# A change to a kernel

A Trainium2 kernel in raw Bass. Each change is traced through the code before it is run; then its result is given, and at the end why.

## The inputs

From the reference program:

~~~python
D_MODEL = 1024
BATCH = 1
SEQ = 256
DEPTH = 2
DEC_BATCH = 1
DEC_SEQ = 512
PAST_LEN = 128
N_MEM = 256
HY_WIDTH = 512
HY_CONV = 3
HY_EMB = 33
HY_BANDS = (HY_EMB - 1) // 2
HY_ORDER = 64
HY_DECAY_TARGET = 1e-2
HY_FAST_PCT = 0.3
HY_SLOW_PCT = 1.5
SSM_WIDTH = 512
SSM_HEAD_DIM = 64
SSM_HEADS = SSM_WIDTH // SSM_HEAD_DIM
SSM_GROUPS = 2
SSM_STATE = 128
SSM_CONV = 5
SSM_CHUNK = 128
BC_WIDTH = SSM_GROUPS * SSM_STATE
XBC_WIDTH = SSM_WIDTH + 2 * BC_WIDTH
MIX_WIDTH = HY_WIDTH + SSM_WIDTH
IN_WIDTH = 3 * HY_WIDTH + SSM_WIDTH + XBC_WIDTH + 2 * SSM_HEADS
XA_HEADS = 4
XA_HEAD_DIM = D_MODEL // XA_HEADS
D_FF = 4 * D_MODEL
EPS = 1e-5
kernel_name = "hyena_ssd_parallel_encoder"
f32 = jnp.float32
~~~

The reference program's inputs, by name, type and shape:

~~~text
x_prompt: float32 [1, 256, 1024]
x_sample: float32 [1, 512, 1024]
mem_prompt: float32 [1, 256, 1024]
mem_sample: float32 [1, 256, 1024]
norm_mix: float32 [2, 1024]
w_in: float32 [2, 1024, 3088]
hy_conv_w: float32 [2, 3, 1536]
hy_conv_b: float32 [2, 1536]
hy_fw1: float32 [2, 33, 64]
hy_fb1: float32 [2, 64]
hy_fw2: float32 [2, 64, 64]
hy_fb2: float32 [2, 64]
hy_fw3: float32 [2, 64, 1024]
hy_fb3: float32 [2, 1024]
hy_sin_freq: float32 [2, 64]
hy_bias: float32 [2, 512]
hy_norm: float32 [2, 512]
ssm_conv_w: float32 [2, 5, 1024]
ssm_conv_b: float32 [2, 1024]
ssm_dt_bias: float32 [2, 2, 8]
ssm_A_log: float32 [2, 2, 8]
ssm_D: float32 [2, 8]
ssm_norm: float32 [2, 512]
w_out: float32 [2, 1024, 1024]
norm_xattn: float32 [2, 1024]
norm_mem: float32 [2, 1024]
w_q: float32 [2, 1024, 1024]
w_kv: float32 [2, 1024, 2048]
w_o: float32 [2, 1024, 1024]
norm_mlp: float32 [2, 1024]
w_up: float32 [2, 1024, 4096]
w_down: float32 [2, 4096, 1024]
norm_final: float32 [1024]
~~~

## The kernel

This version passes the check below. Parts that the changes do not touch are left out, as marked.

~~~python
from contextlib import ExitStack
import numpy as np
import concourse.bass as bass
from concourse import mybir
F32 = mybir.dt.float32
F32R = mybir.dt.float32r
ALU = mybir.AluOpType
ACT = mybir.ActivationFunctionType
AX = mybir.AxisListType
P = 128
DEPTH = 2
D = 1024
KT = D // P
LP, LS = 256, 512
T = LP + LS
TT = T // P
NMEM = 256
M2 = 2 * NMEM
HY = 512
SSM = 512
# ... lines 21 to 28 left out
SEGS = ((0, LP), (LP, T))
C_IN, C_GATE, C_OUT, C_V0, C_K, C_V1, C_Q, C_O, C_MLP = 0, 20, 24, 32, 36, 44, 48, 56, 64
CH = C_MLP + 16 * QUARTERS
# ... lines 32 to 39 stand in the diff
                  ("scw", 40), ("scb", 8), ("hbias", 4), ("hnorm", 4), ("snorm", 4), ("fb1", 1),
                  ("fb2", 1), ("freq", 1), ("dtb", 16), ("alog", 16), ("D", 8), ("fw1", 64), ("fw2", 64),
# ... lines 42 to 52 left out
for _ in range(3):
    _m, _e = np.frexp(_rest)
    _part = float(np.ldexp(np.round(_m * 2 ** 9) / 2 ** 9, _e)) if len(PI_PARTS) < 2 else float(np.float32(_rest))
# ... lines 56 to 62 stand in the diff
    def link(self, ins):
        ins.then_inc(self.sem, 1)
        self.n += 1
        self.eng.wait_ge(self.sem, self.base + self.n)
def build_trunk(nc, xT, memT, wstream, dft, fw3, params, consts, yT):
    ctx = ExitStack()
    with ctx:
        def sem(name):
            return ctx.enter_context(nc.semaphore(name))
        BASE = 16512
        TB = 4 * KT * T
        oX, oA, oB = BASE, BASE + TB, BASE + 3 * TB
# ... lines 75 to 78 left out
        def place(name, shape, off, dt=F32):
            return nc.alloc_sbuf_tensor_at(name, shape, dt, offset=off)
        def small(name, shape, dt=F32):
# ... lines 82 to 95 left out
        rbc = small("rbc", [P, T])
        acc = small("acc", [P, T + 6])
        sq = small("sq", [P, T + 6])
        rmem_bc = small("rmem_bc", [P, M2])
        stat = small("stat", [P, 4, 8])
# ... lines 101 to 107 left out
        zf = place("zf", [P, 4, T], oB)
        x0f = place("x0f", [P, 4, T], oB + 12288)
        ysum = place("ysum", [P, TT, SSM], oB + 24576)
# ... lines 111 to 117 left out
        ztok = place("ztok", [P, TT, HY], oE + 24576)
        ring = place("ring", [P, 2, D], oRING)
        hpm = place("hpm", [P, TT, 2, HY], oA)
        spec = place("spec", [P, 6, 2, HY], oA + 24576)
        fw3s = place("fw3s", [P, D], oA + 24576 + 16384)
        fw3d = place("fw3d", [P, 2, HY], oA + 24576 + 20480)
        xtok = place("xtok", [P, TT, SSM], oE + 12288)
        btok = place("btok", [P, TT, GROUPS, P], oE)
        hst = place("hst", [P, 2, SSM], oHI)
        xw = [place(f"xw{i}", [P, SSM], oHI + 4096 + 2048 * i) for i in range(2)]
# ... lines 128 to 134 stand in the diff
        dte = dtw[:, 1, :]
        m_hi, m_lo = place("m_hi", [P, KT, M2], oE, F32R), place("m_lo", [P, KT, M2], oE + 16384, F32R)
        mraw = place("mraw", [P, 2, M2], oE + 32768)
        kf = place("kf", [P, KT, M2], oA)
# ... lines 139 to 144 left out
        hidf = [place(f"hidf{i}", [P, T], oE + 6144 + 3072 * i) for i in range(2)]
        outs = place("outs", [P, KT, T], oB)
# ... lines 147 to 152 stand in the diff
        G = [ctx.enter_context(nc.psum_tensor(f"G{i}", [P, 1024], F32)) for i in range(2)]
        M = [ctx.enter_context(nc.psum_tensor(f"M{i}", [P, 1024], F32)) for i in range(2)]
        MB = [M[0][:, 0:512], M[0][:, 512:1024], M[1][:, 0:512], M[1][:, 512:1024]]
        GB = [G[0][:, 0:512], G[0][:, 512:1024], G[1][:, 0:512], G[1][:, 512:1024]]
        def c_(name, a=0, b=P):
            o = CONST[name]
            return cst[:, o + a:o + b]
        def par_(name, i=0, n=1, rows=P):
            o = PAR[name] + i
            return par[0:rows, o:o + n]
        ident = c_("ident")
# ... lines 164 to 166 left out
        ring_in = [sem(f"ring_in{i}") for i in range(2)]
        mem_in = [sem(f"mem_in{i}") for i in range(2)]
        fw3_in, out_done = sem("fw3_in"), sem("out_done")
# ... lines 170 to 173 left out
        v_step = sem("vector_step")
# ... lines 175 to 182 left out
        conv_x, silu_d = sem("conv_for_silu"), sem("silu_done")
        gate_ev, gate_raw = sem("gate_evacuated"), sem("gate_copied")
# ... lines 185 to 190 stand in the diff
        nyq_mm, alt_r = sem("nyquist"), sem("tiles_summed")
        inv_mm, yh_r, yh_s, yh_a = sem("inverse_dft"), sem("hyena_y"), sem("hyena_square"), sem("hyena_acc")
        yh_n, yh_hi, y_rdy = sem("hyena_scaled"), sem("hyena_hi"), sem("mixer_ready")
        x_t, x_c = sem("xs_turned"), sem("xs_copied")
        cum_in, cum_mm, cum_c, cum_e = sem("dA_ready"), sem("cum_product"), sem("cum_copied"), sem("cum_exp")
        ssd_mm, cb_c, ssd_d, ssd_e, ssd_w, ssd_y = (sem(n) for n in (
# ... lines 197 to 204 stand in the diff
            "scores", "score_max", "prob_exp", "prob_ready", "prob_turned", "prob_copied", "o_product", "o_hi", "o_ready"))
# ... lines 206 to 210 left out
        def gate_bank(t):
            return GB[t] if t < 4 else MB[t - 2]
        def tr_bank(i):
            return (GB[0], GB[1], MB[3])[i]
        STEPS = ((0, 2, 3), (1, 5, 4), (0, 3, 4), (1, 4, 3), (0, 4, 5), (1, 3, 2), (0, 0, 1), (1, 1, 0))
# ... lines 216 to 226 stand in the diff
            return L * per_layer + 16 * (n // 2 + 1)
        block = ctx.enter_context(nc.Block())
        @block.sync
        def _(sp):
            sp.dma_start(cst[:, :], consts).then_inc(s_cst, 16)
            sp.dma_start(mem_all[:, :, :], memT.rearrange("(k p) t -> p k t", p=P)).then_inc(s_mem0, 16)
            for i in range(AHEAD):
                sp.dma_start(raw[:, i, :], wstream[i]).then_inc(raw_in[i], 16)
# ... lines 235 to 237 left out
            sp.dma_start(par[:, :], params[0]).then_inc(s_par, 16)
            def chunks(L, first, number):
                with sp.Fori(0, number // AHEAD) as i:
                    for s in range(AHEAD):
                        c = L * CH + i * AHEAD + (first + s)
                        sp.wait_ge(hi_done, c * 2 + 2)
                        sp.dma_start(raw[:, s, :], wstream[c + AHEAD]).then_inc(raw_in[s], 16)
            with sp.Fori(0, DEPTH) as L:
                sp.dma_start(ring[0:33, 0, 0:T], dft[N_FEAT][0:33, 0:T]).then_inc(ring_in[0], 16)
                chunks(L, 0, C_OUT)
# ... lines 248 to 263 stand in the diff
                    sp.wait_ge(hi_done, c * 2 + 2)
                    sp.dma_start(raw[:, k % AHEAD, :], wstream[c + AHEAD]).then_inc(raw_in[k % AHEAD], 16)
                    if k < 2:
                        sp.wait_ge(y_rdy, L * 8 + 4)
                    else:
                        sp.wait_ge(m_lod, L * KT + k - 1)
                    sp.dma_start(mraw[:, k % 2, :], memT[k * P:(k + 1) * P, :]).then_inc(mem_in[k % 2], 16)
                chunks(L, C_V0, CH - C_V0)
                sp.wait_ge(xg_mix, L * KT + 2 * KT)
                sp.dma_start(par[:, :], params[L + 1]).then_inc(s_par, 16)
            for k in range(KT):
                sp.wait_ge(out_r, k + 1)
                sp.dma_start(yT[k * P:(k + 1) * P, :], outs[:, k, :]).then_inc(out_done, 16)
            sp.wait_ge(out_done, KT * 16)
        @block.gpsimd
        def _(pool):
            for c in range(DEPTH * CH):
                for h in range(2):
                    part = slice(h * 512, (h + 1) * 512)
# ... lines 283 to 286 left out
        def _(act):
            def split(s, c=None):
                for h in range(2):
                    part = slice(h * 512, (h + 1) * 512)
# ... lines 291 to 294 left out
            def high_part(L, c):
                s = (c + 2) % AHEAD
                act.wait_ge(raw_in[s], L * (CH // AHEAD * 16) + 16 * ((c + 2) // AHEAD + 1))
                split(s, L * CH + c)
# ... lines 299 to 320 left out
            with act.Fori(0, DEPTH) as L:
# ... lines 322 to 324 left out
                for j in range(20):
# ... lines 326 to 332 left out
                    if j < 8:
                        dst = xsf[:, j, :] if j < 4 else bcf[:, j - 4, :]
# ... lines 335 to 360 left out
                def copy_z(t):
                    act.wait_ge(z_t, L * TT + t + 1)
                    act.activation(ztok[:, t, :], MB[t % 2], ACT.Copy).then_inc(z_c, 1)
# ... lines 364 to 367 left out
                act.wait_ge(chunk_used, L * CH + (C_GATE + 4))
                act.wait_ge(ssd_y, L * 12 + 12)
                for t in (4, 5, 0, 1):
                    act.activation(gate[:, t, :], gate_bank(t), ACT.Silu,
                                   scale=rcol[:, t:t + 1]).then_inc(gate_ev, 1)
# ... lines 373 to 378 left out
                act.wait_ge(x_t, L * 9 + 9)
# ... lines 380 to 416 stand in the diff
                    act.activation(A_hi[:, 4 + j, :], zf[:, j, :], ACT.Copy).then_inc(yh_hi, 1)
                for m in range(KT):
                    high_part(L, C_OUT + m)
                    gained(m, (psum_free, L * TILES + (T_OUT + m + 3)), B_hi, par_("g_xa", m), L * 24 + m)
                    act.wait_ge(mem_in[m % 2], L * 64 + 16 * (m // 2 + 1))
                    act.activation(m_hi[:, m, :], mraw[:, m % 2, :], ACT.Copy, scale=par_("g_mem", m)).then_inc(m_hid, 1)
                for m in range(16):
                    high_part(L, C_V0 + m)
                    if m in (3, 15):
                        h = m // 15
                        for t in range(4):
                            act.activation(vt[:, t, h * 512:(h + 1) * 512], MB[t], ACT.Copy,
                                           scale=rmem[:, t:t + 1]).then_inc(v_ev, 1)
                def exps(h):
                    for i in range(3):
# ... lines 432 to 434 left out
                        for t in (2 * i, 2 * i + 1):
                            act.activation(prob[h % 2][:, t, :], sc_bank(t), ACT.Exp, bias=stat[:, 2, t:t + 1],
                                           scale=1.0 / 16.0, accum_out=stat[:, 3, t:t + 1]).then_inc(p_exp, 1)
# ... lines 438 to 523 left out
        def _(pe):
# ... lines 525 to 567 left out
            with pe.Fori(0, DEPTH) as L:
# ... lines 569 to 615 left out
                pe.wait_ge(x_c, L * 9 + 4)
# ... lines 617 to 619 left out
                for d in range(2):
                    mm(MB[2][:, d * 48:(d + 1) * 48], c_(("upper", "lower")[d]), dA[:, d, :, :], start=True, stop=True)
                mm(MB[3][:, 0:96], c_("ones"), dA[:, :, :, :], start=True, stop=True).then_inc(cum_mm, 1)
                for n in range(TT * GROUPS):
                    project(8 + n, None, (lambda: diag(pe, L, n - 2)) if n >= 2 else None)
# ... lines 625 to 631 stand in the diff
                    if t >= 2:
                        pe.wait_ge(z_c, L * TT + (t - 1))
                    for j in range(4):
                        last = turn(MB[t % 2][:, j * P:(j + 1) * P], zf[:, j, t * P:(t + 1) * P], ident)
                    last.then_inc(z_t, 1)
                pe.wait_ge(psum_free, L * TILES + 20 + 2)
# ... lines 638 to 668 left out
                pe.wait_ge(fw3_r, L * 2 + 2)
                for i, t in enumerate((2, 3, 4, 5, 0, 1)):
                    if i == 0:
                        pe.wait_ge(gate_raw, L * 2 + 2)
                    elif i == 1:
                        pe.wait_ge(gate_ev, L * TT + 4)
# ... lines 675 to 682 stand in the diff
                        d, _, t = STEPS[s - 1]
                        pe.wait_ge(h_up, L * 8 + s)
                        if s >= 2:
                            pe.wait_ge(off_f, L * 8 + (s - 1))
                        for g in range(GROUPS):
                            last = mm(O_BANK[:, g * 256:(g + 1) * 256], bcf[:, 2 + g, t * P:(t + 1) * P],
                                      hst[:, d, g * 256:(g + 1) * 256], start=True, stop=True)
                        last.then_inc(off_mm, 1)
                    if s < NS:
                        pe.wait_ge(xw_r, L * 8 + (s + 1))
                        if s == 0:
                            pe.wait_ge(x_c, L * 9 + 9)
                        for g in range(GROUPS):
# ... lines 696 to 792 stand in the diff
                tile(*first[1], None, None, SEGS, (4, 8))
                with pe.Fori(1, KT // 2) as i:
                    for s in range(2):
                        tile(L * CH + i * 2 + (C_OUT + s), s, L * TILES + i * 2 + (T_OUT + s), s, xa)
# ... lines 797 to 881 left out
        def _(dve):
# ... lines 883 to 939 left out
            with dve.Fori(0, DEPTH) as L:
# ... lines 941 to 947 left out
                def conv(j, i, taps, w, bias, dst, unpadded=None):
# ... lines 949 to 953 left out
                    n, first = T + 2, 2 - taps // 2
                    link(ts(dst[:, 0:n], p[:, first:first + n], w(0), bias, ALU.mult, ALU.add))
                    for k in range(1, taps):
# ... lines 957 to 961 left out
                        ins = stt(out=dst[:, 0:n], in0=p[:, first + k:first + k + n], scalar=w(k), in1=dst[:, 0:n],
# ... lines 963 to 977 left out
                def project(j):
# ... lines 979 to 989 left out
                    if n < 8 and n % 2:
                        z = zf[:, n // 2, :]
                        link(tt(z[:, 0:LP], tap[0][:, 0:LP], tap[1][:, 0:LP], ALU.mult))
                        tt(z[:, LP:T], tap[0][:, LP + 2:T + 2], tap[1][:, LP + 2:T + 2], ALU.mult).then_inc(z_rdy, 1)
                        dve.wait_ge(z_rdy, L * 4 + (n // 2 + 1))
# ... lines 995 to 1001 stand in the diff
                tt(dtf[0:16, :], M[0][0:16, 256:1024], rbc[0:16, :], ALU.mult).then_inc(dt_f, 1)
# ... lines 1003 to 1006 left out
                for d in range(2):
                    tt(x4[:, d, :, :], MB[0][:, 0:96].rearrange("p (c d h) -> p c d h", c=TT, d=2)[:, :, d, :],
                       par_("dtb", 8 * d, 8).rearrange("p (c h) -> p c h", c=1).to_broadcast([P, TT, HEADS]),
                       ALU.add).then_inc(dt_mm, 1)
# ... lines 1011 to 1028 left out
                for d in range(2):
                    ins = tt(dA[:, d, :, :], dt_[:, d, :, :],
# ... lines 1031 to 1064 left out
                def take(n):
# ... lines 1066 to 1070 left out
                    tt(y, y, MB[1][:, 0:256], ALU.add).then_inc(ssd_yf, 1)
                for n in range(12):
                    project(8 + n)
                    diffs(n)
                    if n:
# ... lines 1076 to 1081 stand in the diff
                dve.wait_ge(cum_e, L * 3 + 3)
                link(tt(flat(wst), flat(wst), flat(dt_), ALU.mult))
                def heads(a):
                    return a.rearrange("p (h c) -> p h c", h=HEADS)
                def weighted(s):
                    d, t, _ = STEPS[s]
                    if s == 0:
                        dve.wait_ge(chunk_used, L * CH + (C_GATE + 4))
                    tt(heads(xw[s % 2][:, :]), heads(xtok[:, t, :]), over(wst[:, d, t, :], HEADS, 64),
                       ALU.mult).then_inc(xw_r, 1)
                def update(s):
# ... lines 1093 to 1113 stand in the diff
                    n = N_WIN + i // 2
                    dve.wait_ge(f_mm, L * 8 + (3 + i))
                    dve.wait_ge(ring_in[n % 2], ring_value(L, n))
                    win = ring[:, n % 2, (i % 2) * HY:(i % 2 + 1) * HY]
                    ins = tt(hpm[:, t, :, :], G[1 - i % 2][:, :].rearrange("p (a b) -> p a b", a=2),
# ... lines 1119 to 1126 stand in the diff
                link(tt(sq[:, 0:HY], sq[:, 0:HY], hpm[:, 4, 0, :], ALU.add))
                tt(sq[:, 0:HY], sq[:, 0:HY], hpm[:, 5, 0, :], ALU.add).then_inc(alt_r, 1)
                tt(rbc[:, 0:HY], hpm[:, 0, 0, :], hpm[:, 1, 0, :], ALU.add).then_inc(alt_r, 1)
                def spectrum(j):
                    bk, tile = Z_BANKS[j % 2], TILE_ORDER[j]
                    re, im, v, w = spec[:, tile, 0, :], spec[:, tile, 1, :], rbc[:, 0:HY], sq[:, 0:HY]
                    dve.wait_ge(fw_mm, L * 6 + (j + 1))
                    dve.wait_ge(k_cp, L * 12 + (2 * j + 2))
# ... lines 1135 to 1140 left out
                    link(tt(v, bk[1], re, ALU.mult))
                    link(tt(re, bk[1], im, ALU.mult))
                    link(tt(re, w, re, ALU.subtract))
# ... lines 1144 to 1167 stand in the diff
                dve.wait_ge(gate_ev, L * TT + TT)
                for t in range(TT):
                    tt(ysum[:, t, :], ysum[:, t, :], gate[:, t, :], ALU.mult).then_inc(yg_r, 1)
                spectrum(3)
                spectrum(4)
# ... lines 1173 to 1203 stand in the diff
                def scaled(j):
                    stt(out=zf[:, j, :], in0=zf[:, j, :], scalar=par_("hnorm", j), in1=M[1][:, 256:1024],
                        op0=ALU.mult, op1=ALU.mult).then_inc(yh_n, 1)
                scaled(0)
                for j in range(4):
# ... lines 1209 to 1211 left out
                    tt(A_lo[:, 4 + j, :], zf[:, j, :], f(A_hi[:, 4 + j, :]), ALU.subtract).then_inc(y_rdy, 1)
                for m in range(KT):
# ... lines 1214 to 1216 left out
                    stt(out=m_lo[:, m, :], in0=mraw[:, m % 2, :], scalar=par_("g_mem", m), in1=f(m_hi[:, m, :]),
                        op0=ALU.mult, op1=ALU.subtract).then_inc(m_lod, 1)
# ... lines 1219 to 1331 left out
def constants(i):
# ... lines 1333 to 1337 left out
    out[:, CONST["alt"]] = (-1.0) ** np.arange(P)
    out[:, CONST["g_first"]:] = i["norm_mix"][0].reshape(KT, P).T
# ... lines 1340 to 1346 stand in the diff
    start = 0
    windows = {}
    for length, t0 in ((LP, 0), (LS, 2)):
        t = np.linspace(0.0, 1.0, length, dtype=np.float32)[:, None]
        w = (np.float32(2.0 * np.pi / length) * np.arange(length, dtype=np.float32))[:, None]
# ... lines 1352 to 1357 stand in the diff
        win = np.exp(-t * deltas)
        win[0] /= 2
        for n in range(length // P):
# ... lines 1361 to 1389 stand in the diff
    from concourse.bass_utils import run_bass_kernel_spmd
    i = {k: np.asarray(v) for k, v in inputs.items()}
# ... lines 1392 to 1407 left out
~~~

## The check

Each version is built for the chip and then run in the instruction-level simulator with its race detector on. The run must end, and the outputs must be finite and agree with the reference within bounds. A version can fail by a data race, a semaphore race, a deadlock, NaN or inf, wrong values, a read of memory that it has not written, or a refusal by the build. The simulator fills memory that was never written with NaN and refuses most reads of bytes that still belong to an earlier tile.

## Change 1, to the kernel above

~~~diff
--- before.py
+++ after.py
@@ -32,8 +32,8 @@
 AHEAD = 2
 T_IN, T_OUT, T_K, T_Q, T_O, T_MLP = 0, 20, 28, 36, 44, 52
 TILES = T_MLP + 64
-N_FEAT, N_WIN, N_FWD, N_INV = 0, 1, 4, 9
-DFT = N_INV + 5
+N_FEAT, N_WIN, N_FWD, N_INV = 0, 1, 4, 10
+DFT = N_INV + 3
 _off = 0
 PAR = {}
 for _name, _n in (("g_next", 8), ("g_xa", 8), ("g_mem", 8), ("g_mlp", 8), ("hcw", 36), ("hcb", 12),
@@ -56,7 +56,7 @@
     PI_PARTS.append(_part)
     _rest -= _part
 ROUND = 1.5 * 2 ** 23
-V_LAYER = 271
+V_LAYER = 287
 class Chain:
     def __init__(self, eng, sem):
         self.eng, self.sem, self.base, self.n = eng, sem, 0, 0
@@ -128,7 +128,7 @@
         tmp = place("tmp", [P, SSM], oLO)
         junk = place("junk", [P, SSM], oLO + 2048)
         ysf = place("ysf", [P, 4, T], oE + 24576)
-        yh_sq = [sq, place("yh_sq1", [P, T], oA + 7 * 3072)]
+        yh_sq = [sq, place("yh_sq1", [P, T], oA + 7 * 3072), place("yh_sq2", [P, T], oA + 6 * 3072), rbc]
         dtf = place("dtf", [P, T], oB)
         cbs = sq[:, 0:256].rearrange("p (a b) -> p a b", a=2)
         dtw = place("dtw", [P, 4, 96], oB + 3072)
@@ -147,6 +147,8 @@
         mem_all = place("mem_all", [P, KT, M2], oB)
         mem_sq = place("mem_sq", [P, KT, M2], oB + TB)
         x_sq = place("x_sq", [P, KT, T], oB)
+        q_sample = place("q_sample", [P, 4, LS // 2], oA + 12288)
+        q_prompt = place("q_prompt", [P, 4, LP // 2], oA + 16384)
         def q_at(j):
             return qfa[:, j, :] if j < 5 else qfb[:, j - 5, :]
         xa, xb, xm = (A_hi, A_lo), (B_hi, B_lo), (m_hi, m_lo)
@@ -185,6 +187,7 @@
         f_mm, f_arg, f_sin = sem("filter_product"), sem("filter_arg"), sem("filter_sin")
         f_h, z_rdy, fw3_r = sem("filter_ready"), sem("z_ready"), sem("fw3_split")
         fk_mm, fold_h, fold_z = sem("filter_dft"), sem("filters_folded"), sem("z_folded")
+        q_cp = sem("odd_part_copied")
         dt_abs, dt_ex = sem("dt_abs"), sem("dt_exp")
         z_t, z_c = sem("z_turned"), sem("z_copied")
         fw_mm, k_cp, nyq, bank_f = sem("forward_dft"), sem("k_copied"), sem("nyquist_copied"), sem("spectrum_done")
@@ -197,8 +200,8 @@
             "ssd_products", "cb_copied", "ssd_diffs", "ssd_exp", "ssd_weights", "ssd_diag"))
         ssd_yf, xw_r, st_mm, h_up, off_mm, off_f = (sem(n) for n in (
             "ssd_diag_taken", "xw_ready", "state_product", "state_updated", "off_product", "off_taken"))
-        yg_r, yg_s, ys_v, ys_q, ys_n, ys_t, ys_c, ys_hi = (sem(n) for n in (
-            "gated_ready", "gated_square", "ssm_var", "ssm_std", "ssm_scaled", "ssm_turned", "ssm_copied", "ssm_hi"))
+        yg_r, yg_s, ys_v, ys_q, ys_r, ys_n, ys_t, ys_c, ys_hi = (sem(n) for n in (
+            "gated_ready", "gated_square", "ssm_var", "ssm_std", "ssm_rcol", "ssm_scaled", "ssm_turned", "ssm_copied", "ssm_hi"))
         m_hid, m_lod = sem("mem_hi_done"), sem("mem_lo_done")
         v_ev = sem("v_evacuated")
         sc_mm, sc_max, p_exp, p_nrm, p_t, p_tc, o_mm, o_hi, o_lo = (sem(n) for n in (
@@ -216,11 +219,12 @@
         STARTS = (0, 1, 6, 7)
         NS = len(STEPS)
         TILE_ORDER = (0, 1, 4, 5, 2, 3)
-        DUE = (((0,), (1,), (2,), (3,)), ((), (4,), (5,), (6,)), ((), (7,), (), (8,)))
+        Z_TILES = (((3, 5), (2, 4)), ((3, 5), (2, 4)), ((0,), (1,)), ((1,), (0,)), ((2,), (5,)), ((4,), (3,)))
         K_BANKS, S_BANK, O_BANK = (MB[0], MB[1]), MB[2], MB[3]
-        Z_BANKS = ((GB[2], GB[3]), (GB[0], GB[1]))
-        INV_SAMPLE = (MB[0], MB[1], GB[2], GB[3])
-        INV_PROMPT = [MB[2 + j // 2][:, (j % 2) * 256:(j % 2) * 256 + 256] for j in range(4)]
+        Z_BANKS = ((GB[0], GB[1]), (GB[2], GB[3]))
+        INV_SAMPLE = MB
+        INV_PROMPT = [GB[2 + j // 2][:, (j % 2) * 256:(j % 2) * 256 + 256] for j in range(4)]
+        Y_BANKS = (GB[0], GB[1])
         B_BANKS = (MB[2], MB[3], MB[0])
         def ring_value(L, n):
             per_layer = 16 * ((DFT + 1) // 2 if n % 2 == 0 else DFT // 2)
@@ -248,16 +252,19 @@
                 for n in range(1, DFT):
                     if n == 1:
                         sp.wait_ge(chunk_used, L * CH + (C_GATE + 4))
-                        sp.dma_start(fw3s[0:65, :], fw3[L][0:65, :]).then_inc(fw3_in, 16)
+                        sp.dma_start(fw3s[0:66, :], fw3[L][0:66, :]).then_inc(fw3_in, 16)
+                        sp.dma_start(acc[64:66, 0:T], dft[N_FEAT][64:66, 0:T]).then_inc(fw3_in, 16)
                     u = n - 2
                     if u == N_FEAT:
                         sp.wait_ge(f_mm, L * 8 + 1)
                     elif N_WIN <= u < N_FWD:
                         sp.wait_ge(f_h, L * TT + 2 * (u - N_WIN + 1))
-                    elif N_FWD <= u < N_INV:
-                        sp.wait_ge(fw_mm, L * 6 + ((1, 2, 4, 5, 6)[u - N_FWD]))
-                    elif u >= N_INV:
-                        sp.wait_ge(inv_mm, L * 5 + (u - N_INV + 1))
+                    elif u in (N_FWD, N_FWD + 1, N_FWD + 3, N_FWD + 4):
+                        sp.wait_ge(fk_mm, L * 12 + (2, 4, None, 8, 10)[u - N_FWD])
+                    elif u in (N_FWD + 2, N_FWD + 5):
+                        sp.wait_ge(fw_mm, L * 6 + (2 if u == N_FWD + 2 else 6))
+                    elif u == N_INV:
+                        sp.wait_ge(inv_mm, L * 5 + 2)
                     sp.dma_start(ring[:, n % 2, :], dft[n]).then_inc(ring_in[n % 2], 16)
                 for k in range(KT):
                     c = L * CH + C_OUT + k
@@ -380,37 +387,55 @@
                 for i in range(3):
                     act.activation(btok[:, 2 * i:2 * i + 2, :, :], B_BANKS[i].rearrange("p (t g n) -> p t g n", t=2, g=2),
                                    ACT.Copy).then_inc(x_c, 1)
+                def first_state(s):
+                    act.wait_ge(st_mm, L * 8 + (s + 1))
+                    act.activation(hst[:, STEPS[s][0], :], S_BANK, ACT.Copy).then_inc(h_up, 1)
                 for j in range(6):
-                    if j == 5:
-                        for t in range(TT):
-                            act.wait_ge(yg_r, L * TT + t + 1)
-                            act.activation(junk[:, :], ysum[:, t, :], ACT.Square,
-                                           accum_out=stat[:, 2, t:t + 1]).then_inc(yg_s, 1)
-                            act.wait_ge(yg_s, L * TT + t + 1)
-                        for c in (2, 3):
-                            high_part(L, C_GATE + c)
-                    act.wait_ge(fk_mm, L * 6 + (j + 1))
                     for part in range(2):
+                        act.wait_ge(fk_mm, L * 12 + (2 * j + part + 1))
                         act.activation(spec[:, TILE_ORDER[j], part, :], K_BANKS[part], ACT.Copy).then_inc(k_cp, 1)
-                    if j == 0:
+                        if j == 0:
+                            first_state(part)
+                    if j == 1:
                         act.wait_ge(nyq_mm, L + 1)
-                        act.activation(acc[0:1, 0:HY], GB[0][0:1, :], ACT.Copy).then_inc(nyq, 1)
-                        act.activation(acc[32:33, 0:HY], GB[1][0:1, :], ACT.Copy).then_inc(nyq, 1)
+                        act.activation(acc[0:1, 0:HY], GB[2][0:1, :], ACT.Copy).then_inc(nyq, 1)
+                        act.activation(acc[32:33, 0:HY], GB[3][0:1, :], ACT.Copy).then_inc(nyq, 1)
+                    if j in (2, 3):
+                        first_state(4 + j)
+                for t in range(TT):
+                    act.wait_ge(yg_r, L * TT + t + 1)
+                    act.activation(junk[:, :], ysum[:, t, :], ACT.Square,
+                                   accum_out=stat[:, 2, t:t + 1]).then_inc(yg_s, 1)
+                    act.wait_ge(yg_s, L * TT + t + 1)
+                for c in (2, 3):
+                    high_part(L, C_GATE + c)
                 act.wait_ge(ys_v, L + 1)
                 act.activation(stat[:, 1, 0:TT], stat[:, 3, 0:TT], ACT.Sqrt).then_inc(ys_q, 1)
+                act.wait_ge(ys_r, L + 1)
+                def copy_y(t):
+                    act.wait_ge(ys_t, L * TT + t + 1)
+                    act.activation(ysf[:, :, t * P:(t + 1) * P], Y_BANKS[t % 2].rearrange("p (j t) -> p j t", j=4),
+                                   ACT.Copy).then_inc(ys_c, 1)
+                def copy_odd(n, dst, banks):
+                    act.wait_ge(inv_mm, L * 5 + 4 + n)
+                    half = dst.shape[2]
+                    for j in range(4):
+                        act.activation(dst[:, j, :], banks[j][:, half:2 * half], ACT.Copy).then_inc(q_cp, 1)
                 for t in range(TT):
-                    act.wait_ge(ys_t, L * TT + t + 1)
-                    act.activation(ysf[:, :, t * P:(t + 1) * P], MB[2 + t % 2].rearrange("p (j t) -> p j t", j=4),
-                                   ACT.Copy).then_inc(ys_c, 1)
+                    act.activation(ysum[:, t, :], ysum[:, t, :], ACT.Copy, scale=stat[:, 2, t:t + 1]).then_inc(ys_n, 1)
+                    if t:
+                        copy_y(t - 1)
+                    if t == 3:
+                        copy_odd(0, q_prompt, INV_PROMPT)
+                copy_y(TT - 1)
                 act.wait_ge(ys_c, L * TT + TT)
                 for j in range(4):
                     act.activation(A_hi[:, j, :], ysf[:, j, :], ACT.Copy, scale=par_("snorm", j)).then_inc(ys_hi, 1)
-                for n, (a, b) in ((0, SEGS[1]), (4, SEGS[0])):
+                copy_odd(1, q_sample, INV_SAMPLE)
+                for n, (a, b) in ((0, SEGS[0]), (4, SEGS[1])):
                     for j in range(4):
                         act.wait_ge(yh_r, L * 8 + (n + j + 1))
-                        if j >= 2:
-                            act.wait_ge(yh_a, L * 8 + (n + j - 1))
-                        act.activation(yh_sq[j % 2][:, a:b], zf[:, j, a:b], ACT.Square).then_inc(yh_s, 1)
+                        act.activation(yh_sq[j][:, a:b], zf[:, j, a:b], ACT.Square).then_inc(yh_s, 1)
                 std(L * NORMS + 3)
                 for j in range(4):
                     act.wait_ge(yh_n, L * 4 + j + 1)
@@ -625,7 +650,7 @@
                     blocks(pe, L, n)
                 def turn_z(t):
                     if t == 0:
-                        pe.wait_ge(z_rdy, L * 4 + 4)
+                        pe.wait_ge(fold_z, L + 1)
                         pe.wait_ge(cb_c, L * 12 + 12)
                     if t == 1:
                         pe.wait_ge(ssd_yf, L * 12 + 12)
@@ -675,8 +700,8 @@
                     else:
                         pe.wait_ge(f_h, L * TT + (i - 1))
                     for h in range(2):
-                        last = mm(G[1 - i % 2][:, h * 512:(h + 1) * 512], acc[0:65, t * P:(t + 1) * P],
-                                  fw3d[0:65, h, :], start=True, stop=True)
+                        last = mm(G[1 - i % 2][:, h * 512:(h + 1) * 512], acc[0:66, t * P:(t + 1) * P],
+                                  fw3d[0:66, h, :], start=True, stop=True)
                     last.then_inc(f_mm, 1)
                 def handed(s):
                     if s >= 1:
@@ -696,97 +721,105 @@
                             last = mm(S_BANK[:, g * 256:(g + 1) * 256], btok[:, STEPS[s][1], g, :],
                                       xw[s % 2][:, g * 256:(g + 1) * 256], start=True, stop=True)
                         last.then_inc(st_mm, 1)
-                def forward(j, t0, nt, mats):
-                    if j:
-                        pe.wait_ge(k_cp, L * 12 + 2 * j)
-                    else:
-                        pe.wait_ge(x_c, L * 9 + 9)
-                        pe.wait_ge(f_h, L * TT + TT)
-                    if j == 4:
-                        pe.wait_ge(fold_h, L + 1)
-                    due = DUE[j] if j < len(DUE) else ((), (), (), ())
+                def nyquist():
+                    pe.wait_ge(alt_r, L * 2 + 2)
+                    for b, total in ((2, sq), (3, rbc)):
+                        last = mm(GB[b][0:1, :], c_("alt", 0, 1), total[:, 0:HY], start=True, stop=True)
+                    last.then_inc(nyq_mm, 1)
+                def table(n):
+                    pe.wait_ge(ring_in[n % 2], ring_value(L, n))
+                    return ring[:, n % 2, :]
+                def filter_dft(j, tab, t0, nt, due=((), ())):
                     for part in range(2):
+                        if j:
+                            pe.wait_ge(k_cp, L * 12 + (2 * j - 1 + part))
                         for t in range(nt):
-                            last = mm(K_BANKS[part], mats[part][t], hpm[:, t0 + t, part, :], start=(t == 0), stop=(t == nt - 1))
-                        if part == 1:
-                            last.then_inc(fk_mm, 1)
+                            o = (part * nt + t) * P
+                            last = mm(K_BANKS[part], tab[:, o:o + P], hpm[:, t0 + t, part, :], start=(t == 0), stop=(t == nt - 1))
+                        last.then_inc(fk_mm, 1)
                         for step in due[part]:
                             handed(step)
-                    if j == 0:
-                        nyquist()
+                def z_dft(j, tab, due=()):
                     if j >= 2:
                         pe.wait_ge(bank_f, L * 6 + (j - 1))
                     elif j == 1:
                         pe.wait_ge(nyq, L * 2 + 2)
-                    if j == 4:
-                        pe.wait_ge(fold_z, L + 1)
                     for part in range(2):
-                        for t in range(nt):
-                            last = mm(Z_BANKS[j % 2][part], mats[part][t], ztok[:, t0 + t, :], start=(t == 0), stop=(t == nt - 1))
-                        if part == 1:
-                            last.then_inc(fw_mm, 1)
-                        for step in due[2 + part]:
-                            handed(step)
-                def nyquist():
-                    pe.wait_ge(alt_r, L * 2 + 2)
-                    for b, total in ((0, sq), (1, rbc)):
-                        last = mm(GB[b][0:1, :], c_("alt", 0, 1), total[:, 0:HY], start=True, stop=True)
-                    last.then_inc(nyq_mm, 1)
-                def forward_sample(j, n, t0, nt):
-                    pe.wait_ge(ring_in[n % 2], ring_value(L, n))
-                    r = ring[:, n % 2, :]
-                    forward(j, t0, nt, [[r[:, p * 512 + t * P:p * 512 + (t + 1) * P] for t in range(nt)]
-                                        for p in range(2)])
-                forward_sample(0, N_FWD, 2, 4)
-                forward_sample(1, N_FWD + 1, 2, 4)
-                n = N_FWD + 2
-                pe.wait_ge(ring_in[n % 2], ring_value(L, n))
-                r = ring[:, n % 2, :]
-                for i in range(2):
-                    o = [(2 * p + i) * 256 for p in range(2)]
-                    forward(2 + i, 0, 2, [[r[:, o[p] + t * P:o[p] + (t + 1) * P] for t in range(2)]
-                                          for p in range(2)])
-                forward_sample(4, N_FWD + 3, 2, 2)
-                forward_sample(5, N_FWD + 4, 4, 2)
+                        tiles = Z_TILES[j][part]
+                        for i, t in enumerate(tiles):
+                            o = (part * len(tiles) + i) * P
+                            last = mm(Z_BANKS[j % 2][part], tab[:, o:o + P], ztok[:, t, :], start=(i == 0),
+                                      stop=(i == len(tiles) - 1))
+                    last.then_inc(fw_mm, 1)
+                    for step in due:
+                        handed(step)
+                tab = table(N_FWD)
+                pe.wait_ge(x_c, L * 9 + 9)
+                pe.wait_ge(f_h, L * TT + TT)
+                filter_dft(0, tab, 2, 4, ((0,), (1,)))
+                filter_dft(1, table(N_FWD + 1), 2, 4, ((2,), (3,)))
+                nyquist()
+                tab = table(N_FWD + 2)
+                z_dft(0, tab[:, 0:512], (4,))
+                z_dft(1, tab[:, 512:1024], (5,))
+                tab = table(N_FWD + 3)
+                filter_dft(2, tab[:, 0:512], 0, 2, ((), (6,)))
+                filter_dft(3, tab[:, 512:1024], 0, 2, ((), (7,)))
+                tab = table(N_FWD + 4)
+                z_dft(2, tab[:, 0:256])
+                z_dft(3, tab[:, 256:512], (8,))
+                pe.wait_ge(fold_h, L + 1)
+                filter_dft(4, tab[:, 512:1024], 2, 2)
+                tab_z = table(N_FWD + 5)
+                filter_dft(5, tab_z[:, 0:512], 4, 2)
+                z_dft(4, tab_z[:, 512:768])
                 def turn_y(t):
                     pe.wait_ge(ys_n, L * TT + t + 1)
                     if t >= 2:
                         pe.wait_ge(ys_c, L * TT + (t - 1))
                     for j in range(4):
-                        last = turn(MB[2 + t % 2][:, j * P:(j + 1) * P], ysum[:, t, j * P:(j + 1) * P], ident)
+                        last = turn(Y_BANKS[t % 2][:, j * P:(j + 1) * P], ysum[:, t, j * P:(j + 1) * P], ident)
                     last.then_inc(ys_t, 1)
-                pe.wait_ge(bank_f, L * 6 + 5)
-                pe.wait_ge(k_cp, L * 12 + 12)
-                for i in range(4):
-                    n = N_INV + i
-                    pe.wait_ge(ring_in[n % 2], ring_value(L, n))
-                    if i == 3:
-                        pe.wait_ge(bank_f, L * 6 + 6)
-                    for part in range(2):
-                        for jj in range(4):
-                            last = mm(INV_SAMPLE[jj], spec[:, i, part, jj * P:(jj + 1) * P],
-                                      ring[:, n % 2, part * 512:(part + 1) * 512],
+                def inverse_sample(i, tab):
+                    for jj in range(4):
+                        for part in range(2):
+                            sine = part == 0 if i < 2 else part == 1
+                            last = mm(INV_SAMPLE[jj][:, part * 256:(part + 1) * 256],
+                                      spec[:, i, int(sine), jj * P:(jj + 1) * P], tab[:, part * 256:(part + 1) * 256],
                                       start=(i == 0 and part == 0), stop=(i == 3 and part == 1))
                     last.then_inc(inv_mm, 1)
-                    if i < 3:
-                        turn_y(2 * i)
-                        turn_y(2 * i + 1)
-                n = N_INV + 4
-                pe.wait_ge(ring_in[n % 2], ring_value(L, n))
+                tab = table(N_INV)
+                pe.wait_ge(k_cp, L * 12 + 12)
+                pe.wait_ge(off_f, L * 8 + 8)
+                inverse_sample(0, tab[:, 0:512])
+                inverse_sample(1, tab[:, 512:1024])
+                z_dft(5, tab_z[:, 768:1024])
+                tab = table(N_INV + 1)
+                pe.wait_ge(bank_f, L * 6 + 5)
+                inverse_sample(2, tab[:, 0:512])
+                turn_y(0)
+                turn_y(1)
+                pe.wait_ge(bank_f, L * 6 + 6)
+                tab_p = table(N_INV + 2)
+                for jj in range(4):
+                    for part in range(2):
+                        for i in range(2):
+                            o = (2 * part + i) * P
+                            last = mm(INV_PROMPT[jj][:, part * P:(part + 1) * P],
+                                      spec[:, 4 + i, int(part != i), jj * P:(jj + 1) * P], tab_p[:, o:o + P],
+                                      start=(i == 0), stop=(i == 1))
+                last.then_inc(inv_mm, 1)
+                turn_y(2)
+                turn_y(3)
+                inverse_sample(3, tab[:, 512:1024])
+                turn_y(4)
+                turn_y(5)
+                first = [(L * CH + C_OUT + s, s, L * TILES + T_OUT + s, s, xa) for s in range(2)]
                 pe.wait_ge(ys_c, L * TT + TT)
-                for jj in range(4):
-                    for i in range(2):
-                        for part in range(2):
-                            o = (2 * part + i) * 256
-                            last = mm(INV_PROMPT[jj], spec[:, 4 + i, part, jj * P:(jj + 1) * P],
-                                      ring[:, n % 2, o:o + 256],
-                                      start=(i == 0 and part == 0), stop=(i == 1 and part == 1))
-                last.then_inc(inv_mm, 1)
-                first = [(L * CH + C_OUT + s, s, L * TILES + T_OUT + s, s, xa) for s in range(2)]
                 tile(*first[0], (y_rdy, L * 8), None, SEGS, (0, 4))
                 pe.wait_ge(yh_r, L * 8 + 4)
                 tile(*first[1], None, None, SEGS, (0, 4))
-                pe.wait_ge(yh_a, L * 8 + 8)
+                pe.wait_ge(yh_a, L * 2 + 2)
                 stat_sum()
                 stat_bcast(L * NORMS + 3, rcol)
                 tile(*first[0], (y_rdy, L * 8), None, SEGS, (4, 8))
@@ -995,7 +1028,6 @@
                 statistics(L * NORMS + 2, L * 3 + 2)
                 for j in range(3):
                     project(j)
-                link(dve.memset(acc[64:65, 0:T], 1.0))
                 filter_args(1)
                 project(3)
                 dve.wait_ge(dt_p, L + 1)
@@ -1076,6 +1108,16 @@
                         take(n - 1)
                     weights(n)
                 take(11)
+                def pair(a, b):
+                    link(tt(a, a, b, ALU.add))
+                    return stt(out=b, in0=b, scalar=-2.0, in1=a, op0=ALU.mult, op1=ALU.add)
+                zs = zf[:, :, LP:T].rearrange("p j (s c) -> p j s c", s=4)
+                zp = zf[:, :, 0:LP].rearrange("p j (s c) -> p j s c", s=2)
+                link(pair(zs[:, :, 0, :], zs[:, :, 3, ::-1]))
+                link(pair(zs[:, :, 2, :], zs[:, :, 1, ::-1]))
+                link(pair(zs[:, :, 0, :], zs[:, :, 2, :]))
+                link(pair(zs[:, :, 3, :], zs[:, :, 1, :]))
+                pair(zp[:, :, 0, :], zp[:, :, 1, ::-1]).then_inc(fold_z, 1)
                 dve.wait_ge(chunk_used, L * CH + (C_GATE + 4))
                 for t in (2, 3):
                     ts(gate[:, t, :], gate_bank(t), rcol[:, t:t + 1], None, ALU.mult).then_inc(gate_raw, 1)
@@ -1093,21 +1135,19 @@
                     d, t, _ = STEPS[s]
                     dve.wait_ge(st_mm, L * 8 + (s + 1))
                     h = hst[:, d, :]
-                    if s in STARTS:
-                        dve.tensor_copy(h, S_BANK).then_inc(h_up, 1)
-                    else:
+                    if s not in STARTS:
                         link(tt(heads(h), heads(h), over(dec[:, d, t, :], HEADS, 64), ALU.mult))
                         tt(h, h, S_BANK, ALU.add).then_inc(h_up, 1)
-                    dve.wait_ge(h_up, L * 8 + (s + 1))
+                        dve.wait_ge(h_up, L * 8 + (s + 1))
                 def take_off(s):
                     d, _, t = STEPS[s]
                     dve.wait_ge(off_mm, L * 8 + (s + 1))
                     tt(heads(tmp[:, :]), heads(O_BANK), over(ecum[:, d, t, :], HEADS, 64), ALU.mult).then_inc(off_f, 1)
                     dve.wait_ge(off_f, L * 8 + (s + 1))
                     link(tt(ysum[:, t, :], ysum[:, t, :], tmp[:, :], ALU.add))
-                dve.wait_ge(fw3_in, L * 16 + 16)
+                dve.wait_ge(fw3_in, L * 32 + 32)
                 for part, op in enumerate((ALU.add, ALU.subtract)):
-                    tt(fw3d[0:65, part, :], fw3s[0:65, 0:HY], fw3s[0:65, HY:D], op).then_inc(fw3_r, 1)
+                    tt(fw3d[0:66, part, :], fw3s[0:66, 0:HY], fw3s[0:66, HY:D], op).then_inc(fw3_r, 1)
                 weighted(0)
                 weighted(1)
                 for i, t in enumerate((2, 3, 4, 5, 0, 1)):
@@ -1119,8 +1159,7 @@
                              win.rearrange("p (a b) -> p a b", a=1).to_broadcast([P, 2, HY]), ALU.mult)
                     if t in (0, 2):
                         link(ins)
-                        link(tt(hpm[0:1, t, 0, :], hpm[0:1, t, 0, :], hpm[0:1, t, 1, :], ALU.add))
-                        ins = dve.tensor_copy(hpm[0:1, t, 1, :], hpm[0:1, t, 0, :])
+                        ins = tt(hpm[0:1, t, 0, :], hpm[0:1, t, 0, :], hpm[0:1, t, 1, :], ALU.add)
                     ins.then_inc(f_h, 1)
                 dve.wait_ge(f_h, L * TT + TT)
                 link(tt(sq[:, 0:HY], hpm[:, 2, 0, :], hpm[:, 3, 0, :], ALU.add))
@@ -1144,24 +1183,19 @@
                     link(tt(im, bk[0], im, ALU.mult))
                     tt(im, im, v, ALU.add).then_inc(bank_f, 1)
                     dve.wait_ge(bank_f, L * 6 + (j + 1))
-                def fold(a, b):
-                    link(tt(a, a, b, ALU.add))
-                    return stt(out=b, in0=b, scalar=-2.0, in1=a, op0=ALU.mult, op1=ALU.add)
                 for s in range(NS):
                     update(s)
                     if s + 2 < NS:
                         weighted(s + 2)
                     if s >= 1:
                         take_off(s - 1)
-                    if s == 3:
+                    if s == 4:
+                        dve.wait_ge(fk_mm, L * 12 + 4)
+                        pair(hpm[:, 2:4, :, :], hpm[:, 4:6, :, :]).then_inc(fold_h, 1)
+                    if s == 5:
                         dve.wait_ge(nyq, L * 2 + 2)
                         spectrum(0)
-                    if s == 4:
-                        dve.wait_ge(fk_mm, L * 6 + 2)
-                        fold(hpm[:, 2:4, :, :], hpm[:, 4:6, :, :]).then_inc(fold_h, 1)
                     if s == 6:
-                        dve.wait_ge(fw_mm, L * 6 + 2)
-                        fold(ztok[:, 2:4, :], ztok[:, 4:6, :]).then_inc(fold_z, 1)
                         spectrum(1)
                 take_off(NS - 1)
                 spectrum(2)
@@ -1173,31 +1207,33 @@
                 dve.wait_ge(yg_s, L * TT + TT)
                 ts(stat[:, 3, 0:TT], stat[:, 2, 0:TT], 1.0 / SSM, EPS, ALU.mult, ALU.add).then_inc(ys_v, 1)
                 dve.wait_ge(ys_q, L + 1)
-                link(dve.reciprocal(stat[:, 2, 0:TT], stat[:, 1, 0:TT]))
-                for t in range(TT):
-                    ts(ysum[:, t, :], ysum[:, t, :], stat[:, 2, t:t + 1], None, ALU.mult).then_inc(ys_n, 1)
+                dve.reciprocal(stat[:, 2, 0:TT], stat[:, 1, 0:TT]).then_inc(ys_r, 1)
                 spectrum(5)
-                def hyena(a, b, banks, n):
+                def hyena(a, b, banks, odd, n):
+                    half = (b - a) // 2
                     for j in range(4):
                         z = zf[:, j, a:b]
-                        link(stt(out=z, in0=z, scalar=par_("hbias", j), in1=banks[j], op0=ALU.mult, op1=ALU.add))
+                        dve.wait_ge(q_cp, L * 8 + (n + j + 1))
+                        link(tt(z[:, 0:half], banks[j][:, 0:half], odd[:, j, :], ALU.add))
+                        link(tt(z[:, 2 * half - 1:half - 1:-1], banks[j][:, 0:half], odd[:, j, :], ALU.subtract))
                         tt(z, z, x0f[:, j, a:b], ALU.mult).then_inc(yh_r, 1)
-                    for j in range(4):
-                        dve.wait_ge(yh_s, L * 8 + (n + j + 1))
-                        if j == 0:
-                            dve.tensor_copy(acc[:, a:b], yh_sq[0][:, a:b]).then_inc(yh_a, 1)
+                def hyena_sum(a, b, n):
+                    for j in range(1, 4):
+                        dve.wait_ge(yh_s, L * 8 + (4 * n + j + 1))
+                        ins = tt(acc[:, a:b], yh_sq[0][:, a:b] if j == 1 else acc[:, a:b], yh_sq[j][:, a:b], ALU.add)
+                        if j < 3:
+                            link(ins)
                         else:
-                            tt(acc[:, a:b], acc[:, a:b], yh_sq[j % 2][:, a:b], ALU.add).then_inc(yh_a, 1)
-                        dve.wait_ge(yh_a, L * 8 + (n + j + 1))
+                            ins.then_inc(yh_a, 1)
+                hyena(0, LP, INV_PROMPT, q_prompt, 0)
                 dve.wait_ge(inv_mm, L * 5 + 3)
                 for j in range(4):
                     dve.wait_ge(ys_hi, L * 4 + (j + 1))
                     stt(out=A_lo[:, j, :], in0=ysf[:, j, :], scalar=par_("snorm", j), in1=f(A_hi[:, j, :]),
                         op0=ALU.mult, op1=ALU.subtract).then_inc(y_rdy, 1)
-                dve.wait_ge(inv_mm, L * 5 + 4)
-                hyena(LP, T, INV_SAMPLE, 0)
-                dve.wait_ge(inv_mm, L * 5 + 5)
-                hyena(0, LP, INV_PROMPT, 4)
+                hyena(LP, T, INV_SAMPLE, q_sample, 4)
+                hyena_sum(0, LP, 0)
+                hyena_sum(LP, T, 1)
                 variance(L * NORMS + 3, TT, 1.0 / HY)
                 one_over(L * NORMS + 3, rcol)
                 dve.wait_ge(st_bc, L * NORMS + 3)
@@ -1340,7 +1376,12 @@
     return out
 def frequencies(length):
     k = np.arange(length)
-    return k if length == LP else np.concatenate([k[1::2], k[0::4], k[2::4]])
+    return np.concatenate([k[0::2], k[1::2]] if length == LP else [k[1::2], k[0::4], k[2::4]])
+def shifted(k, t, length):
+    angle = np.pi / (2 * length) * ((k[:, None] * (2 * t[None, :] + 1)) % (4 * length))
+    out = np.stack([np.cos(angle), -np.sin(angle)])
+    out[1, k == 0] = -(-1.0) ** t
+    return out
 def dft_stream():
     chunks = np.zeros((DFT, P, D), np.float32)
     bands = 16
@@ -1352,6 +1393,8 @@
         f = np.linspace(1e-4, bands - 1, bands, dtype=np.float32)[None, :]
         feats = np.concatenate([t, np.cos(f * w), -np.sin(f * w)], axis=-1)
         chunks[N_FEAT, 0:33, start:start + length] = feats.T
+        chunks[N_FEAT, 64, start:start + length] = 1
+        chunks[N_FEAT, 65, start] = 1
         start += length
         low, high = np.log(1e-2) / 1.5, np.log(1e-2) / 0.3
         deltas = np.abs(np.linspace(low, high, HY, dtype=np.float32))
@@ -1361,29 +1404,51 @@
             windows[t0 + n] = win[n * P:(n + 1) * P]
     for n, t in enumerate((2, 3, 4, 5, 0, 1)):
         chunks[N_WIN + n // 2, :, (n % 2) * HY:(n % 2 + 1) * HY] = windows[t]
-    for length, first_f, first_i in ((LS, (N_FWD, N_FWD + 1, N_FWD + 3, N_FWD + 4), N_INV), (LP, N_FWD + 2, N_INV + 4)):
-        nt = length // P
-        freq = frequencies(length)
-        k, t = freq[:, None], np.arange(length)[None, :]
-        ang = np.pi / length * ((k * t) % (2 * length))
-        re, im = np.cos(ang), -np.sin(ang)
-        im[freq == 0] = (-1.0) ** np.arange(length)
-        fwd = np.stack([re, im]).reshape(2, nt, P, nt, P)
-        inv = np.stack([re, im]) / length
-        inv[:, freq == 0] /= 2
-        inv = inv.reshape(2, nt, P, length)
+    for length in (LS, LP):
+        nt, half = length // P, length // 2
+        freq = frequencies(length).reshape(nt, P)
+        lags, front, back = np.arange(length), np.arange(half), half - 1 - np.arange(half)
+        fwd, z_tab, inv = [], [], []
+        for k in freq:
+            angle = np.pi / length * ((k[:, None] * lags[None, :]) % (2 * length))
+            lag = np.stack([np.cos(angle), -np.sin(angle)]).reshape(2, P, nt, P)
+            even = k[0] % 2 == 0
+            if length == LS and even:
+                lag = lag[:, :, 0:2]
+            fwd.append(lag.transpose(3, 0, 2, 1).reshape(P, -1))
+            sym, anti = (0, 1) if even else (1, 0)
+            e, o = shifted(k, front, length)[sym], shifted(k, back, length)[anti]
+            if length == LS:
+                e, o = ([(a[:, 0:P] + m) / 2, (a[:, 0:P] - m) / 2] for a, m in
+                        ((e, e[:, :P - 1:-1]), (shifted(k, back[P:], length)[anti], shifted(k, half - 1 - back[P:], length)[anti])))
+                if even:
+                    m_even = k[0] % 4 == 0
+                    parts = [e[0], o[1]] if m_even else [e[1], o[0]]
+                else:
+                    parts = o + e
+            else:
+                parts = [e, o] if even else [o, e]
+            z_tab.append(np.concatenate([a.T for a in parts], axis=1))
+            back_to = shifted(k, front, length) / length
+            back_to[:, k == 0] /= 2
+            inv.append([back_to[sym], back_to[anti]])
         if length == LS:
-            for j in range(nt):
-                chunks[first_f[j]] = fwd[:, j].transpose(3, 0, 2, 1).reshape(P, D)
-                chunks[first_i + j] = inv[:, j].transpose(1, 0, 2).reshape(P, D)
+            chunks[N_FWD], chunks[N_FWD + 1] = fwd[0], fwd[1]
+            chunks[N_FWD + 2] = np.concatenate(z_tab[0:2], axis=1)
+            chunks[N_FWD + 4, :, 512:] = fwd[2]
+            chunks[N_FWD + 5] = np.concatenate([fwd[3], z_tab[2], z_tab[3]], axis=1)
+            for i in range(nt):
+                chunks[N_INV + i // 2, :, (i % 2) * 512:(i % 2 + 1) * 512] = np.concatenate(inv[i], axis=1)
         else:
-            chunks[first_f] = fwd.transpose(4, 0, 1, 3, 2).reshape(P, D)
-            chunks[first_i] = inv.transpose(2, 0, 1, 3).reshape(P, D)
+            chunks[N_FWD + 3] = np.concatenate(fwd, axis=1)
+            chunks[N_FWD + 4, :, 0:512] = np.concatenate(z_tab, axis=1)
+            chunks[N_INV + 2, :, 0:512] = np.concatenate([inv[i][part] for part in range(2) for i in range(2)], axis=1)
     return chunks
 def filter_outputs(i):
     out = np.zeros((DEPTH, P, D), np.float32)
     out[:, 0:64] = i["hy_fw3"]
     out[:, 64] = i["hy_fb3"]
+    out[:, 65, 0:HY] = out[:, 65, HY:D] = i["hy_bias"]
     return out
 def kernel(**inputs):
     import concourse.bacc as bacc
~~~

### Trace

1. Hunks in order.
 - Constants: `N_INV` 9→10, DFT 14→13, `V_LAYER` 271→287.
 - `yh_sq` gets four buffers (`sq`, oA+21504, oA+18432, `rbc`); `q_sample` and `q_prompt` are placed in oA.
 - Semaphores `q_cp` and `ys_r`; a new bank map (Z in G, inverse sample in MB, prompt in GB[2..3], Y in GB[0..1]).
 - SP: 66 rows of fw3, a DMA into `acc[64:66]`, new ring waits.
 - ACT: start states, per-part K copies, ysum scaling, odd copies.
 - PE: `turn_z` waits `fold_z`; K=66; the whole transform order.
 - DVE: memset gone, z folded in `zf`, `update` lighter, `hyena` and `hyena_sum`.
 - Host: half-sample-shifted tables and a bias row.

2. Is `V_LAYER = 287` the true link count?
 - Removed: memset 1, ztok fold 1, window rows 2, reciprocal 1 (−5).
 - Added: z pairs 2·4+1 = 9, `hyena` 16 against 8, `hyena_sum` 2·2 = 4 (+21).
 - The net +16 matches 271→287.

3. Ring. Slot 0 holds n=0,2..12 (7 loads), slot 1 holds n=1..11 (6); `ring_value` gives 7 and 6.
 - n=6 waits fk_mm 2 and n=7 waits fk_mm 4, the ends of filter 0 and filter 1.
 - n=8 waits fw_mm 2. n=9 waits fk_mm 8, the last use of table 7.
 - n=10 waits fk_mm 10; table 8 serves z 2, z 3 and then filter 4, whose second part is 10.
 - n=11 waits fw_mm 6, because `tab_z` is last used by z 5. n=12 waits inv_mm 2.
 - Each wait names the last reader of its slot.

4. `acc[64:66]`: who writes it before K=66 reads it? The DMA shares `fw3_in`, and DVE waits `L * 32 + 32`, the sum of both transfers. PE waits `fw3_r` after that. Layer 1 rewrites these rows behind `chunk_used`. Accesses to acc in left-out statistics lines cannot be listed. The old memset sat on DVE before `project(3)`, so row 64 had no later DVE writer.

5. State steps, by hand.
 - Filter 0: `handed(0)` raises st_mm 1, `first_state(0)` raises h_up 1, `handed(1)` raises st_mm 2, `first_state(1)` raises h_up 2.
 - `handed(2)` waits h_up 2 before st_mm 3, and DVE's `update(2)` waits st_mm 3, so its read of ACT-written `hst` is ordered through PE although DVE's own h_up wait is gone.
 - Steps 2..5 increment from DVE. `handed(6)` waits h_up 6 before st_mm 7, which `first_state(6)` waits on, so the two incrementers of h_up never overlap.
 - `handed(8)` waits h_up 8, which also clears MB[2].

6. Could the new order deadlock?
 - DVE s=4 needs fk_mm 4 and off_mm 4; `handed(4)` follows z 0.
 - z 1 needs nyq from ACT j=1, which needs filter 1 and `nyquist()`, both already issued.
 - s=5 runs spectrum 0 with fw_mm 1 and k_cp 2; s=6 runs spectrum 1; z 3 needs bank_f 2, then `handed(8)`.
 - `take_off(7)` precedes spectrum 2, which frees z 4.
 - ACT at t=3 has done ys_n 4, then `copy_y(2)`, then waits inv_mm 4. PE needs bank_f 6 and table 12 for the prompt, and ys_n 3 with ys_c 1 for `turn_y(2)`. `turn_y(4)` needs ys_n 5 and ys_c 3, reachable in ACT's order. No cycle appears.

7. PSUM reuse by PE.
 - Z uses GB[0..1] and GB[2..3] alternately, from z 2 on behind bank_f; z 0 and nyquist in GB[2..3] are behind f_h, and z 1 is behind nyq.
 - Inverse sample takes MB after k_cp 12, off_f 8 and h_up 8. Y takes GB[0..1] after bank_f 5, prompt GB[2..3] after bank_f 6.
 - `start=(i == 0 and part == 0)` clears a bank once; part 1 then overwrites clear columns, the idiom the Trainium skill's PSUM page allows. Prompt groups open and close one after another.

8. SBUF reuse.
 - `q_sample` covers oA+12288..16384 and `q_prompt` runs to 18432: A_hi rows 4 and 5, inside hpm. PE's hpm reads precede inv_mm 4, and A_hi 4+j is written only after `yh_n`.
 - `yh_sq2` and `yh_sq1` are A_hi rows 6 and 7, free likewise. `rbc` and `sq` are last used by spectrum 5 before `yh_r`.
 - A_lo rows 0..3 cover spec tiles 0..2; inv_mm 3 means sample 0, 1 and 2 are done. `ysf` covers ztok, whose last reader z 5 precedes `turn_y(0)` on PE.

9. Values.
 - `pair` leaves a+b and a−b. The sample segments become e+ (tile 2), o+ (tile 3), e− (tile 4) and o− (tile 5), with o read at 127−i and 128+i.
 - Odd k: re from (3,5), im from (2,4), matching `o + e`. k≡0 mod 4 uses tiles 2 and 5, `[e[0], o[1]]`; k≡2 uses 4 and 3, `[e[1], o[0]]`. Prompt even is (0),(1), odd is (1),(0), matching.
 - Inverse: P+Q goes to n, P−Q to 511−n through `z[:, 2 * half - 1:half - 1:-1]`, which stops at 256.
 - The k=0 slot is Nyquist: −sin(π(2t+1)/2) = −(−1)^t, as written, and halved on return.
 - Bias: 2·bias in the sum part, times window 0.5 at lag 0, plus a difference of zero, gives bias once. Dropping the copy into part 1 is harmless because −sin at lag 0 is zero and nyquist uses part 0.

10. Bank sharing between readers. `INV_PROMPT` puts j=0,1 in GB[2] and j=2,3 in GB[3]. ACT copies `banks[j][:, half:2 * half]`; DVE waits only `q_cp` n+j+1, then reads `banks[j][:, 0:half]`. At j=0 DVE reads GB[2] columns 0:128 while ACT may read 384:512 for j=1, and nothing orders the two. The skill's PSUM page says two engines reading one bank × quadrant together collide on silicon, disjoint columns included. Both are reads of complete groups, so no data dependence breaks; whether the simulated check counts two reads as a conflict is not shown. In the sample half each j has its own MB bank, so the matter is confined to the prompt.

11. Squares and sums. `hyena_sum` waits yh_s 4n+j+1 with j from 1, so j=0 is covered. `yh_a` rises twice a layer, and PE waits `L * 2 + 2`. ysum scaling on ACT waits `ys_r`, and PE waits `ys_n`. These close.

12. Weighing. Counts, ring slots, banks, overlays and transform algebra all agree. The riskiest access is the ACT/DVE pair of reads in GB[2] and GB[3]; `dve.wait_ge(q_cp, L * 8 + (n + j + 1))` orders the data but not the bank. If read against read is flagged, the result would be a bank conflict. The forecast is a pass, with that as the leading doubt.

Verdict before the run: it passes the check (chance of passing: 63 in 100).

### Result

The version failed with a data race.

~~~text
PsumBankConflict: PSUM bank conflict (core 0): DVE READ(G1) and the earlier Activation READ(G1) both use PSUM bank 2, partitions 0-31, and nothing orders them: the earlier instruction is Activation instruction #231 and engine DVE is only synchronized with Activation instructions through #230.
Prior Instruction I-2115 : ACT Activation out=[dt.float32@q_prompt_129_set+128:[[512, 128], [1, 128]]] in=[dt.float32@G1_set+384:[[1024, 128], [1, 128]], 0, 1, 0] func=ActivationFunctionType.Copy  update:S[odd_part_copied]++1
Current Instruction I-11830 : DVE TensorTensor wait:S[odd_part_copied]>=R[DVE_tmp_10300] out=[dt.float32@zf_75_set:[[3072, 128], [1, 128]]] in=[dt.float32@G1_set:[[1024, 128], [1, 128]], dt.float32@q_prompt_129_set:[[512, 128], [1, 128]]] op=AluOpType.add  update:S[vector_step]++1
~~~

## Trying a fix

Step 10 found it. Activation #231 is `copy_odd` at j=1, reading G1 from 384; DVE's G1 read at 0 is `hyena` at j=0, synchronized through #230. Its wait must cover both copies of the bank; `INV_PROMPT`'s other pair, in GB[3], needs the same.

~~~diff
--- before.py
+++ after.py
@@ -1214,5 +1214,5 @@
                     for j in range(4):
                         z = zf[:, j, a:b]
-                        dve.wait_ge(q_cp, L * 8 + (n + j + 1))
+                        dve.wait_ge(q_cp, L * 8 + (n + 2 * (j // 2) + 2))
                         link(tt(z[:, 0:half], banks[j][:, 0:half], odd[:, j, :], ALU.add))
                         link(tt(z[:, 2 * half - 1:half - 1:-1], banks[j][:, 0:half], odd[:, j, :], ALU.subtract))
~~~

The waits become 2, 2, 4, 4, so ACT has left GB[2] or GB[3] before DVE reads it; the sample half gets 6, 6, 8, 8. Each `copy_odd` call issues its four copies after one `inv_mm` wait and waits for nothing from `hyena`, so no cycle arises. Link counts stay. The remaining risk is a second fault behind the first, in the overlays, the `acc` rows or the values. Chance of passing: 80 in 100.

The patched version passed the check.

The run confirms that covering both copies of a shared bank removes the conflict reported in GB[2]. The message named only that bank; with the patch none is reported in GB[3] either. The patch cures the fault, and adds order that the sample half does not need: there j=0 and j=2 now wait for the copy of j=1 and j=3 as well, although `INV_SAMPLE = MB` gives each its own bank, so that possible overlap is given up. The patched version was not run on a chip.

## Why change 1 failed

The rule goes by bank and partitions: disjoint columns do not excuse two engines, nor does it that both only read. Before the change ACT did not read the products of the inverse transform; DVE's `hyena` alone took them, so no wait between two readers of them was needed.

A chip would be harmed if the reads overlap. The Trainium skill's PSUM page reports that a ScalarE read against a VectorE read on one bank and quadrant raises `PSUM_COLLISION` and mostly returns wrong data.

The trace in hindsight. Step 10 found the exact pair, banks and columns, and cited the rule that condemns it, then set it aside because "whether the simulated check counts two reads as a conflict is not shown". The check runs with a race detector, and the skill page counts reads against reads among the collisions, so the unordered pair was reason enough to forecast a failure. Step 12 said that the wait "orders the data but not the bank" and still counted banks among the things that agree and forecast a pass. The last sentence of step 4 goes too far: the old `hyena` wrote all rows of `acc`, row 64 included, later in the layer. That came after the products that read the row, and the memset wrote the row anew in each layer, so the slip decides nothing.

Step 7 checked PE's reuse of banks; only step 10 looked at two evacuating engines. The patched version shows that nothing else in the change fails the check. The recounts in steps 2 and 3, of `V_LAYER` (−5, +21) and of the ring loads (7 and 6), hold.

To carry over. When a change splits the evacuation of PSUM between ScalarE and VectorE, list the blocks that share a bank and require that a wait on one side or the other orders every two accesses of the two engines to that bank in the same 32-partition quadrant, reads against reads and disjoint columns included.
